# A change to a kernel

A Trainium2 kernel in raw Bass. Each change is traced through the code before it is run; then its result is given, and at the end why.

## The inputs

From the reference program:

~~~python
D_MODEL = 1024
BATCH = 1
SEQ = 256
DEPTH = 1
CHUNK = 64
EPS = 1e-6
GLA_HEADS = 4
GLA_DK = D_MODEL // 2
GLA_DV = D_MODEL
GLA_HK = GLA_DK // GLA_HEADS
GLA_HV = GLA_DV // GLA_HEADS
GLA_GATE_RANK = 16
GLA_GATE_NORMALIZER = 16.0
SSM_EXPAND = 2
SSM_DINNER = SSM_EXPAND * D_MODEL
SSM_HEADDIM = 64
SSM_HEADS = SSM_DINNER // SSM_HEADDIM
SSM_GROUPS = 8
SSM_HPG = SSM_HEADS // SSM_GROUPS
SSM_DSTATE = 128
SSM_CONV = 4
SSM_CONV_DIM = SSM_DINNER + 2 * SSM_GROUPS * SSM_DSTATE
MOE_GROUPS = 4
MOE_EPG = 8
MOE_EXPERTS = MOE_GROUPS * MOE_EPG
MOE_TOPK = 2
MOE_DFF = 256
N_BRANCH = 2
N_MOD = 6
IN_SIZES = (GLA_DK, GLA_DK, GLA_DV, GLA_DV, GLA_GATE_RANK, SSM_DINNER, SSM_CONV_DIM, SSM_HEADS, N_BRANCH * D_MODEL)
D_IN = GLA_DK + GLA_DK + GLA_DV + GLA_DV + GLA_GATE_RANK + SSM_DINNER + SSM_CONV_DIM + SSM_HEADS + N_BRANCH * D_MODEL
kernel_name = 'hybrid_gla_ssd_hmoe_adaln'
~~~

The reference program's inputs, by name, type and shape:

~~~text
x: float32 [1, 256, 1024]
c: float32 [1, 1024]
ada_w: float32 [1, 1024, 6144]
ada_b: float32 [1, 6144]
norm1_g: float32 [1, 1024]
w_in: float32 [1, 1024, 11312]
gla_w_gk2: float32 [1, 16, 512]
gla_b_gk: float32 [1, 512]
gla_norm_g: float32 [1, 256]
conv_w: float32 [1, 4, 4096]
conv_b: float32 [1, 4096]
dt_bias: float32 [1, 32]
a_log: float32 [1, 32]
d_skip: float32 [1, 32]
ssm_norm_g: float32 [1, 2048]
w_oa: float32 [1, 1024, 1024]
w_ob: float32 [1, 2048, 1024]
w_out: float32 [1, 1024, 1024]
norm2_g: float32 [1, 1024]
router_group_w: float32 [1, 1024, 4]
router_group_b: float32 [1, 4]
router_expert_w: float32 [1, 1024, 32]
router_expert_b: float32 [1, 32]
expert_w1: float32 [1, 4, 8, 1024, 256]
expert_w3: float32 [1, 4, 8, 1024, 256]
expert_w2: float32 [1, 4, 8, 256, 1024]
final_norm_g: float32 [1024]
~~~

## The kernel

This version passes the check below. Parts that the changes do not touch are left out, as marked.

~~~python
from contextlib import ExitStack
import concourse.bass as bass
import numpy as np
from concourse import mybir
F32, F32R, I32 = mybir.dt.float32, mybir.dt.float32r, mybir.dt.int32
ALU = mybir.AluOpType
ACT = mybir.ActivationFunctionType
AX_X = mybir.AxisListType.X
P = 128
T = 256
TT = T // P
D = 1024
KD = D // P
CH = 64
# ... lines 15 to 18 left out
DI = SH * SP_
CONV_CH, TAPS = DI + 2 * SG * NS, 4
E, EG, FF = 32, 8, 256
# ... lines 22 to 27 stand in the diff
OFF = {}
_at = 0
for _n, _w in (("q", 512), ("k", 512), ("v", 1024), ("g", 1024), ("gk", RANK), ("z", DI), ("xbc", CONV_CH),
               ("dt", SH), ("gate", 2 * D)):
    OFF[_n] = _at
    _at += _w
# ... lines 34 to 48 stand in the diff
BLOCKS += [(_n, i) for _n in ("oa", "ob", "out") for i in range(2)]
PIECES = []
for _n, _i in BLOCKS:
# ... lines 52 to 57 stand in the diff
TOKEN_MAJOR = ("k", "v", "g", "z", "out")
# ... lines 59 to 66 stand in the diff
        PLAN += [("tr", _i - 1, 0), ("tr", _i - 1, 1)]
    if ("xbc", _i - 1) in ADA_AFTER:
        PLAN += [("adc", ADA_AFTER["xbc", _i - 1])]
    if ("xbc", _i) in ADA_AFTER:
        PLAN += [("ada", ADA_AFTER["xbc", _i])]
PLAN += [("unit", "k", 0), ("ada", 7), "acum", ("gklin", 0), ("gklin", 1)]
PLAN += [("unit", "q", 0), ("adc", 7), ("ada", 8), ("gsuf", 0), ("gsuf", 1), "gdec"]
for _i in range(2):
    PLAN += [("unit", "v", _i), ("adc", 8 + _i), ("ada", 9 + _i)] + [("arow", _i, j) for j in range(4)]
PLAN += [("cb", 0), ("cb", 1)]
for _i in range(2):
    PLAN += [("unit", "g", _i), ("adc", 10 + _i)] + [("ada", 11)] * (_i == 0) + [("gU", c, hp) for c in (2 * _i, 2 * _i + 1) for hp in range(2)]
for _i in range(5):
# ... lines 80 to 82 left out
    else:
        PLAN += [("U", _i - 1, c) for c in range(3)] + [(n, _i - 1, t) for n in ("off", "diag") for t in range(TT)]
PLAN += [("unit", "gate", 1)] + [("oaT", i) for i in range(4)]
for _i in range(2):
    PLAN += [("unit", "gate", 2 + _i)] + [("gtb", w, h) for w in (2 * _i, 2 * _i + 1) for h in range(2)]
PLAN += [("unit", "oa", 0)] + [("obT", i) for i in range(8)] + [("unit", "oa", 1)]
PLAN += [("unit", n, i) for n in ("ob", "out") for i in range(2)]
# ... lines 90 to 95 stand in the diff
    if _n[0] == "unit":
        for _h in range(2):
            _at += 2 if _n[1] == "ob" else 1
            PIECES_OF[_n[1:], _h] = _at
    PIECES_OF[_n] = _at
def trunk(nc, x, final_norm_g, x_t, params, pieces, small_w, gk2_rows, router_w, expert_pieces, out):
    with ExitStack() as ctx:
        def sb(name, *dims):
            return ctx.enter_context(nc.sbuf_tensor(name, [P, *dims], F32))
        rounded = {}
        def sb2(name, *dims):
            with nc.sbuf_tensor(name, [P, *dims], F32) as plain:
                pass
            rounded[name] = ctx.enter_context(nc.sbuf_tensor(name + "_rounded", [P, *dims], F32R))
            return plain
        def sem(name):
            return ctx.enter_context(nc.semaphore(name))
# ... lines 113 to 120 stand in the diff
        r_xs = sb2("r_xs", 4096)
        r_bt = sb2("r_bt", 2048)
        r_ct = sb2("r_ct", 2048)
        r_btm = sb2("r_btm", 2048)
        r_lm = sb2("r_lm", 4096)
        r_st = sb2("r_st", 4096)
        r_pv = sb2("r_pv", 3, 512)
        def view(region, pattern, **kw):
            return region[:].rearrange(pattern, **kw)
# ... lines 130 to 133 left out
        xT = r_xs[:, 0:2048].rearrange("p (k t) -> p k t", k=KD)
        x_sqT = r_lm[:, 0:2048].rearrange("p (k t) -> p k t", k=KD)
        norm_m, norm_y, norm_s = (r_lm[:, 2048 + i * T:2048 + (i + 1) * T] for i in range(3))
# ... lines 137 to 140 left out
        u_cv = r_lm[:, 0:1024].rearrange("p (b a t) -> p b a t", b=2, a=2)
# ... lines 142 to 158 left out
        h_parts = rounded["hT"][:], as_k("x_sb")
# ... lines 160 to 165 left out
        gt1b = view(r_k, "p d -> p d")
        gt2b = view(r_q, "p d -> p d")
        s2b, sh2b = r_ct[:, 0:D], r_ct[:, D:2 * D]
        diag = r_pv[:, 0:2, :]
        m_tmp = r_pv[:, 2, :]
        h2 = view(r_v, "p (t d) -> p t d", t=TT)
# ... lines 172 to 178 stand in the diff
        fng = r_k[:, 0:D]
        sq_d = r_lm[:, 0:D]
        sq_end = r_xs[:, 0:D]
        pickS = rounded["r_pv"][:, 0:2, :].rearrange("p b (t e r) -> p b t e r", t=TT, e=4)
        hsel = view(r_lm, "p (b k e r) -> p b k e r", b=2, k=KD, e=4)
        x_rows = r_lm[:, 0:KD * W].rearrange("p (k r) -> p k r", k=KD)
        hid = r_pv[:, 2, 0:2 * P].rearrange("p (b f) -> p b f", b=2)
        hidT = r_pv[:, 2, 2 * P:4 * P].rearrange("p (b f) -> p b f", b=2)
# ... lines 187 to 192 stand in the diff
        late = {}
        at = 0
        for name, dims in (("wr", (KD, 36)), ("rb", (36,)), ("lg", (TT, 36)), ("rt", (24, TT, 8)), ("rt4", (TT, 4, EG)),
# ... lines 196 to 209 left out
        jt = r_k[:, 0:3 * JOBS * E].rearrange("p (a b) -> p a b", b=E)
        jobs_i = late["ints"][:, 0:JOBS + 1].bitcast(I32)
        rows_i = late["ints"][:, 12:16].bitcast(I32)
        sq = sb("sq", 256)
# ... lines 214 to 221 stand in the diff
        mod = sb("mod", 48)
        st = sb("st", 16)
        dtb = sb("dtb", 5, TT, SH)
        dt, dA, acum, eacum, dend = (dtb[:, i] for i in range(5))
        dt_abs = sb("dt_abs", TT, SH)
        cdec = sb("cdec", NC, SH)
        gdec = sb("gdec", GH, NC)
# ... lines 229 to 235 stand in the diff
            sem(n) for n in ("hi_ok lo_ok half_read ob_read ada_read h_full h_hi m_full m_hi ob_hi oa_hi "
                             "h_lo").split())
        bank_full = [sem(f"bank_full{i}") for i in range(8)]
        bank_free = [sem(f"bank_free{i}") for i in range(8)]
        y_stored = [sem(f"y_stored{i}") for i in range(4)]
        pick_ok, sel_full, sel_taken, up_full, silu_up, hid_ok, turned, hid_back, down_full, y_out = (
            sem(n) for n in "pick_ok sel_full sel_taken up_full silu_up hid_ok turned hid_back down_full y_out".split())
        (jobs_ok, x_free, x_loaded, x_pick, x_sel, x_taken, x_up, x_silu, x_hid, x_turned, x_back, x_down, x_out, x_stored, moe_done,
         rows_ok, y_sum, rows_zeroed) = (sem(n) for n in (
# ... lines 245 to 251 stand in the diff
        (x_sq, c_done, sm_done, a_exp, dt_sp, dA_done, ones_done, conv_step, conv_done,
         silu_done, gk_in, gk_l, gk_done, kdec_done, eac_done, rhs_done, L_done, gO_sq, xdd_done, skip_done,
         y_done, y_sq, ob_done, diag_done, x2_sq, x2n_done, rt_in, rt_e, rt_in2, rt_e2, mask_ok,
         x3_sq, fin_done, out_done) = (
            sem(n) for n in (
                "x_sq c_done sm_done a_exp dt_sp dA_done ones_done conv_step conv_done silu_done "
# ... lines 258 to 263 left out
        def mix_wait(eng, name):
            bank, b, turn = mix(name)
            eng.wait_ge(bank_full[b], turn + 1)
# ... lines 267 to 269 left out
        def mix_taken(eng, name):
            _, b, turn = mix(name)
            eng.wait_ge(bank_free[b], turn + 1)
# ... lines 273 to 275 left out
        def unit_wait(eng, name, half):
            bank, b, turn = unit(name, half)
            eng.wait_ge(bank_full[b], turn + 1)
            return bank
        def unit_used(name, half):
            return bank_free[unit(name, half)[1]]
        def unit_taken(eng, name, half):
            _, b, turn = unit(name, half)
            eng.wait_ge(bank_free[b], turn + 1)
        def piece_used(eng, p_):
            kind, i, h, r = p_
            if kind == "ada":
                if h:
                    mix_wait(eng, ("ada", i))
                else:
                    eng.wait_ge(ada_read, ADA_ORDER.index(i) + 1)
            elif p_ in HALVES:
                eng.wait_ge(half_read, HALVES.index(p_) + 1)
            elif p_ in OB_FIRST:
                eng.wait_ge(ob_read, OB_FIRST.index(p_) + 1)
# ... lines 296 to 311 stand in the diff
            return par[:, PAR[name][0] + i:PAR[name][0] + i + n]
        def heads(ap):
            return ap.rearrange("p (h q) -> p h q", q=SP_)
        def over(ap, n):
# ... lines 316 to 336 stand in the diff
                if p_ == ("out", 1, 1, 0):
                    for h in range(2):
                        unit_taken(sp, ("oa", 1), h)
                    sp.dma_start(r_btm[:, 0:KD * 36 + 36], router_w).then_inc(s_wr, 16)
            mix_wait(sp, ("obT", 7))
            load_moe(0)
            load_moe(1)
            for h in range(2):
                unit_wait(sp, ("oa", 1), h)
            load_moe(2)
            for h in range(2):
                unit_wait(sp, ("ob", 1), h)
            load_moe(3)
            load_moe(4)
# ... lines 351 to 361 stand in the diff
            mix_wait(sp, "router")
            load_moe(15)
            for j in range(MOE_SLOTS, 3 * E):
                e, part = divmod(j - MOE_SLOTS, 3)
                sp.wait_ge(down_full if part == 2 else up_full, e + 1)
                load_moe(j)
            for k in range(4):
                sp.wait_ge(y_stored[k], 32 * (E // 4))
            sp.wait_ge(jobs_ok, 1)
            sp.wait_ge(rows_zeroed, 16 * (JOBS * W // P))
            sp.sem_inc(x_free, 1)
            extra = sp.value_load(jobs_i[0:1, JOBS:JOBS + 1], min_val=0, max_val=JOBS)
            with sp.If(extra > 0):
                with sp.Fori(1, extra + 1) as j:
                    sp.wait_ge(x_free, j)
                    e = sp.value_load(jobs_i[0:1, bass.ds(j - 1, 1)], min_val=0, max_val=E - 1)
                    for h in range(3):
                        sp.dma_start(moe_slots[h], expert_pieces[e * 3 + h]).then_inc(x_loaded, 16)
                    sp.wait_ge(x_out, j)
                    for h in range(2):
                        sp.dma_start(y_rows[bass.ds(j * W + (E - 1) * W, W), h * CW:(h + 1) * CW],
                                     y_row[h * W:(h + 1) * W, 0]).then_inc(x_stored, 16)
                    sp.wait_ge(x_stored, j * 32)
                    sp.sem_inc(x_free, 1)
            sp.sem_inc(moe_done, 1)
            for t in range(TT):
                sp.wait_ge(fin_done, t + 1)
                sp.dma_start(out[0, t * P:(t + 1) * P, :], x_sb[:, t]).then_inc(out_done, 16)
            sp.wait_ge(out_done, 16 * TT)
        @block.gpsimd
        def _(pool):
            n = [0]
            def link(ins):
# ... lines 395 to 401 stand in the diff
            pool.wait_ge(s_par, 16)
            for i in range(4):
# ... lines 404 to 423 left out
            pool.dma_start(fng, final_norm_g.partition_broadcast(P)).then_inc(s_fng, 16)
# ... lines 425 to 433 left out
        def _(act):
            n = [0]
            def link(ins):
                n[0] += 1
                ins.then_inc(s_act, 1)
                act.wait_ge(s_act, n[0])
            split = [0]
            def before(name):
                split_to(min(PIECES_OF[name] + AHEAD, len(SPLITS)))
            def split_to(count):
                while split[0] < count:
                    p_ = SPLITS[split[0]]
                    split[0] += 1
                    loaded(act, p_)
                    n_split = SPLIT_AT[p_]
                    if n_split >= HIGHS:
                        piece_used(act, SPLITS[n_split - HIGHS])
                    nc.scalar.copy(high_of(p_), slot_of(p_)).then_inc(hi_ok, 1)
# ... lines 452 to 458 stand in the diff
                if n_ >= 2:
                    mix_wait(act, ("adc", ADA_ORDER[n_ - 2]))
                nc.scalar.copy(ada_sum[:, n_ % 2], bank[:]).then_inc(mix_used(("ada", i)), 1)
# ... lines 462 to 470 stand in the diff
                    nc.scalar.copy(h_parts[0][:, 2 * i:2 * i + 2], h_f[:, 2 * i:2 * i + 2]).then_inc(h_hi, 1)
            def silu_out(g):
# ... lines 473 to 481 left out
            for i in range(8):
                for half in range(2):
                    g = 2 * i + half
                    before((("xbc", i), half))
# ... lines 486 to 493 stand in the diff
                    before("small")
                    nc.scalar.activation(rows[:, 1, :], rows[:, 1, :], ACT.Exp).then_inc(a_exp, 1)
# ... lines 496 to 498 left out
                if 1 <= i <= 6:
                    for t in range(TT):
# ... lines 501 to 503 left out
                        nc.scalar.copy(dst, bank[:]).then_inc(mix_used(("tr", i - 1, t)), 1)
# ... lines 505 to 507 left out
            for t in range(TT):
                before((("k", 0), t))
                bank = unit_wait(act, ("k", 0), t)
                nc.scalar.copy(k_tm[:, t], bank[:]).then_inc(unit_used(("k", 0), t), 1)
# ... lines 512 to 532 left out
            for h in range(2):
                before((("q", 0), h))
                bank = unit_wait(act, ("q", 0), h)
                nc.scalar.mul(qT[:, 2 * h:2 * h + 2].rearrange("p h t -> p (h t)"), bank[:], HK ** -0.5).then_inc(
                    unit_used(("q", 0), h), 1)
            for i in range(2):
                for t in range(TT):
                    before((("v", i), t))
                    bank = unit_wait(act, ("v", i), t)
                    nc.scalar.copy(v_tm[:, t, i * CW:(i + 1) * CW], bank[:]).then_inc(unit_used(("v", i), t), 1)
# ... lines 543 to 548 left out
            for i in range(2):
                for t in range(TT):
                    before((("g", i), t))
                    bank = unit_wait(act, ("g", i), t)
                    nc.scalar.activation(g_sb[:, t, i * CW:(i + 1) * CW], bank[:], ACT.Silu).then_inc(
# ... lines 554 to 577 left out
            for i in range(4):
                for t in range(TT):
                    before((("z", i), t))
                    bank = unit_wait(act, ("z", i), t)
# ... lines 582 to 587 left out
            for i in range(4):
                for h in range(2):
                    before((("gate", i), h))
                    bank = unit_wait(act, ("gate", i), h)
# ... lines 592 to 612 left out
            for i in range(4):
                before((("ob", i // 2), i % 2))
                act.wait_ge(m_full, i + 1)
                nc.scalar.copy(m_parts[0][:, 2 * i:2 * i + 2], mT[:, 2 * i:2 * i + 2]).then_inc(m_hi, 1)
# ... lines 617 to 629 left out
            for t in range(TT):
                act.wait_ge(x2n_done, t + 1)
                nc.scalar.copy(h2_parts[0][:, t], h2[:, t]).then_inc(h2_hi, 1)
# ... lines 633 to 636 left out
            def rows_of_quarter(m):
# ... lines 638 to 640 left out
                nc.scalar.copy(hsel[:, m // 4 % 2, 2 * (m % 4):2 * (m % 4) + 2].rearrange("p k e r -> p (k e r)"),
                               ps[4 + m % 4][:]).then_inc(sel_taken, 1)
            def silu_of(e):
# ... lines 644 to 646 left out
                nc.scalar.activation(hid_s[:, e % 2], ps[e % 2][:, 0:P], ACT.Silu).then_inc(silu_up, 1)
            def output(e):
# ... lines 649 to 651 left out
                nc.scalar.copy(y_row[:, e % 2], ps[2 + e % 2][:]).then_inc(y_out, 1)
                act.wait_ge(y_out, e + 1)
                for h in range(2):
                    act.dma_start(y_rows[e * W:(e + 1) * W, h * CW:(h + 1) * CW], y_row[h * W:(h + 1) * W, e % 2]).then_inc(
# ... lines 656 to 667 left out
            with act.If(extra > 0):
                with act.Fori(1, extra + 1) as j:
# ... lines 670 to 675 left out
                    nc.scalar.activation(hid_s[:, 0], ps[0][:, 0:P], ACT.Silu).then_inc(x_silu, 1)
                    act.wait_ge(x_down, j)
                    nc.scalar.copy(y_row[:, 0], ps[2][:]).then_inc(x_out, 1)
            for t in range(TT):
# ... lines 680 to 682 left out
                nc.scalar.activation(sq_end, x_sb[:, t], ACT.Square, accum_out=st[:, 4 + t:5 + t]).then_inc(x3_sq, 1)
        @block.vector
        def _(dve):
            n = [0]
            def link(ins):
                n[0] += 1
                ins.then_inc(s_dve, 1)
                dve.wait_ge(s_dve, n[0])
            def rstd(ap, width):
# ... lines 692 to 698 left out
                for step in range(3):
                    link(nc.vector.tensor_tensor(s, y, y, ALU.mult))
                    link(nc.vector.scalar_tensor_tensor(s, s, -0.5, m, ALU.mult, ALU.mult))
# ... lines 702 to 708 stand in the diff
                    nc.vector.tensor_tensor(low_of(p_), slot_of(p_), high_of(p_).bitcast(F32), ALU.subtract).then_inc(
                        lo_ok, 1)
            def modulation_out(i):
                if i >= 4:
                    before(("adc", i))
                bank = mix_wait(dve, ("adc", i))
                nc.vector.scalar_tensor_tensor(mod[:, 4 * i:4 * i + 4], bank[:, 0:4], 1.0 / 32, col("ada_b", 4 * i, 4), ALU.mult,
                                               ALU.add).then_inc(mix_used(("adc", i)), 1)
# ... lines 717 to 722 left out
            link(nc.vector.tensor_scalar(norm_y.bitcast(I32), norm_s.bitcast(I32), -1.0, float(0x5F3759DF), ALU.mult, ALU.add))
            for step in range(3):
                link(nc.vector.tensor_tensor(norm_s, norm_y, norm_y, ALU.mult))
# ... lines 726 to 735 stand in the diff
                ks = slice(8 + 4 * n_, 12 + 4 * n_)
                link(nc.vector.scalar_tensor_tensor(mod[:, ks], mod[:, ks], 1.0, col("norm1", 4 * n_, 4), ALU.add, ALU.mult))
                for k in range(4 * n_, 4 * n_ + 4):
                    nc.vector.tensor_scalar(h_f[:, k], xT[:, k], mod[:, 8 + k:9 + k], mod[:, k:k + 1], ALU.mult,
                                            ALU.add).then_inc(h_full, 1)
                for i in (2 * n_, 2 * n_ + 1):
                    dve.wait_ge(h_hi, i + 1)
# ... lines 743 to 748 stand in the diff
                dve.wait_ge(ones_done, 1)
                nc.vector.tensor_copy(gkT[0:RANK, :], bank[0:RANK, 0:T])
                nc.vector.tensor_tensor(dt, bank[:, T:T + TT * SH].rearrange("p (t h) -> p t h", t=TT),
                                        rows[:, 0:1, :].to_broadcast([P, TT, SH]), ALU.add).then_inc(mix_used("small"), 1)
# ... lines 753 to 760 left out
            for g in range(16):
# ... lines 762 to 786 left out
                if g % 2 == 0 and ("xbc", g // 2 - 2) in ADA_AFTER:
                    modulation_out(ADA_AFTER["xbc", g // 2 - 2])
            modulation_out(6)
            before("acum")
            bank = mix_wait(dve, "acum")
            nc.vector.tensor_copy(acum, bank[:, 0:64].rearrange("p (t h) -> p t h", t=TT))
# ... lines 793 to 798 stand in the diff
                bank = mix_wait(dve, ("gklin", t))
                nc.vector.tensor_copy(gk_ls[:, t], bank[:]).then_inc(mix_used(("gklin", t)), 1)
# ... lines 801 to 904 left out
            for i in range(4):
                before(("oaT", i))
                mix_wait(dve, ("oaT", 3))
                bank, _, _ = mix(("oaT", i))
# ... lines 909 to 952 left out
            for name in ("oa", "ob"):
                for i in range(2):
                    for h in range(2):
                        before(((name, i), h))
                        bank = unit_wait(dve, (name, i), h)
# ... lines 958 to 970 left out
                        ins.then_inc(unit_used((name, i), h), 1)
                        unit_taken(dve, (name, i), h)
            dve.wait_ge(s_x, 16)
            for i in range(2):
                for t in range(TT):
                    before((("out", i), t))
                    bank = unit_wait(dve, ("out", i), t)
# ... lines 978 to 980 left out
                    ins.then_inc(unit_used(("out", i), t), 1)
# ... lines 982 to 996 left out
            dve.wait_ge(s_wr, 16)
            nc.vector.tensor_tensor(lg, bank[:, 0:TT * 36].rearrange("p (t n) -> p t n", t=TT),
                                    rb.unsqueeze(1).to_broadcast([P, TT, 36]), ALU.add).then_inc(mix_used("router"), 1)
# ... lines 1000 to 1030 left out
            nc.vector.tensor_tensor(mask.rearrange("p t (g e) -> p t g e", g=4), over(R[2][:, :, 0:4], EG),
                                    R[19].unsqueeze(2).to_broadcast([P, TT, 4, EG]), ALU.mult).then_inc(mask_ok, 1)
# ... lines 1033 to 1094 left out
            def hidden(e):
# ... lines 1096 to 1098 left out
                nc.vector.tensor_tensor(hid[:, e % 2], ps[e % 2][:, P:2 * P], hid_s[:, e % 2], ALU.mult).then_inc(hid_ok, 1)
            def hidden_turned(e):
# ... lines 1101 to 1103 left out
                nc.vector.tensor_copy(hidT[:, e % 2], ps[e % 2][:, 2 * P:3 * P]).then_inc(hid_back, 1)
# ... lines 1105 to 1121 left out
            with dve.If(extra > 0):
                with dve.Fori(1, extra + 1) as j:
# ... lines 1124 to 1127 left out
                    nc.vector.tensor_tensor(hid[:, 0], ps[0][:, P:2 * P], hid_s[:, 0], ALU.mult).then_inc(x_hid, 1)
                    dve.wait_ge(x_turned, j)
                    nc.vector.tensor_copy(hidT[:, 0], ps[0][:, 2 * P:3 * P]).then_inc(x_back, 1)
# ... lines 1131 to 1137 left out
            dve.wait_ge(s_fng, 16)
# ... lines 1139 to 1144 left out
        def _(pe):
# ... lines 1146 to 1150 left out
            def full(name):
                return bank_full[mix(name)[1]]
            def mm(o, l, r, start=True, stop=True):
# ... lines 1154 to 1161 stand in the diff
                    loaded(pe, p_)
                    for k in range(KD):
# ... lines 1164 to 1169 stand in the diff
                for m in range(4):
                    ins = mm(bank[:, m:m + 1], ada_sum[:, ADA_ORDER.index(i) % 2, m * P:(m + 1) * P], ones[:, 0:1])
                ins.then_inc(full(("adc", i)), 1)
            def split_product(o, l, r, start, stop):
                for n_, (a_, b_) in enumerate(((0, 0), (0, 1), (1, 0))):
                    ins = mm(o, l[a_], r[b_], start and n_ == 0, stop and n_ == 2)
                return ins
            def parts(p_):
                pe.wait_ge(lo_ok, SPLIT_AT[p_] + 1)
                return high_of(p_), low_of(p_)
            def bank_of(u, half):
                bank, b, turn = unit(u, half)
                if turn:
                    pe.wait_ge(bank_free[b], turn)
                return bank, bank_full[b]
# ... lines 1185 to 1202 stand in the diff
                for half in range(2):
                    w = parts((*u, half, 0))
                    for t in range(TT):
                        bank, done = bank_of(u, t)
                        for k in range(KD):
# ... lines 1208 to 1211 left out
                        if half:
                            ins.then_inc(done, 1)
# ... lines 1214 to 1217 left out
            def transposed(name, pieces, rows=P):
                bank = begin(name)
                at = 0
                for src in pieces:
# ... lines 1222 to 1239 stand in the diff
                    pe.wait_ge(s_small, 32)
                    bank = begin("small")
                    for k in range(KD):
                        mm(bank[0:RANK, 0:T], wsm[:, k, 0:RANK], h_f[:, k], k == 0, k == KD - 1)
                    for t in range(TT):
                        for k in range(KD):
                            ins = mm(bank[:, T + t * SH:T + (t + 1) * SH], h_f[:, k, t * P:(t + 1) * P], wsm[:, k, RANK:], k == 0,
# ... lines 1247 to 1252 stand in the diff
                        transposed(("tr", i - 1, t), [src[:, m, t * P:(t + 1) * P] for m in range(4)])
                if ("xbc", i - 1) in ADA_AFTER:
                    modulation_columns(ADA_AFTER["xbc", i - 1])
                if ("xbc", i) in ADA_AFTER:
                    modulation(ADA_AFTER["xbc", i])
# ... lines 1258 to 1267 left out
            for t in range(TT):
                mm(begin(("gklin", t))[:], gkT[:, t * P:(t + 1) * P], wgk2).then_inc(full(("gklin", t)), 1)
# ... lines 1270 to 1273 left out
            for t in range(TT):
                mm(begin(("gsuf", t))[:], after, gk_ls[:, t]).then_inc(full(("gsuf", t)), 1)
# ... lines 1276 to 1281 left out
            def rows_of_sums(t):
                pe.wait_ge(rhs_done, t + 1)
                for j in range(4):
                    mm(begin(("arow", t, j))[:], same, rhsL[:, 8 * j:8 * j + 8]).then_inc(full(("arow", t, j)), 1)
# ... lines 1286 to 1372 left out
            for i in range(4):
# ... lines 1374 to 1383 left out
                if i >= 2:
                    for w in (2 * i - 4, 2 * i - 3):
                        for h in range(2):
                            pe.wait_ge(diag_done, 2 * w + h + 1)
                            mm(begin(("gtb", w, h))[:], ones, diag[:, h]).then_inc(full(("gtb", w, h)), 1)
# ... lines 1389 to 1411 left out
            pe.wait_ge(s_wr, 16)
# ... lines 1413 to 1424 left out
            mm(bank[:, 2 * E:3 * E], ones, mask[:, 1], False, True).then_inc(full("pos"), 1)
# ... lines 1426 to 1436 left out
            def up(halves, bank, rows_, done):
# ... lines 1438 to 1440 left out
                ins.then_inc(done, 1)
            def down(w2, hidden_, bank, done):
# ... lines 1443 to 1446 left out
                ins.then_inc(done, 1)
# ... lines 1448 to 1466 left out
            def turn_of(e):
                pe.wait_ge(hid_ok, e + 1)
                nc.tensor.transpose(ps[e % 2][:, 2 * P:3 * P], hid[:, e % 2], ident).then_inc(turned, 1)
# ... lines 1470 to 1488 left out
            with pe.If(extra > 0):
                with pe.Fori(1, extra + 1) as j:
# ... lines 1491 to 1496 left out
                    nc.tensor.transpose(ps[0][:, 2 * P:3 * P], hid[:, 0], ident).then_inc(x_turned, 1)
                    pe.wait_ge(x_back, j)
                    down(down_w(2), hidT[:, 0], ps[2], x_down)
def by_partition(w):
    return np.ascontiguousarray(w.reshape(-1, P, w.shape[-1]).transpose(1, 0, 2))
# ... lines 1502 to 1509 stand in the diff
    small = np.concatenate([w_in[:, OFF["gk"]:OFF["gk"] + RANK], w_in[:, OFF["dt"]:OFF["dt"] + SH]], axis=1)
    experts = np.empty((3 * E, P, KD * HC), np.float32)
# ... lines 1512 to 1518 left out
    col = {n: inputs[n_][0].reshape(-1, P).T for n, n_ in (("conv_w", "conv_w"), ("conv_b", "conv_b"), ("ssm_g", "ssm_norm_g"),
                                                           ("norm1", "norm1_g"), ("norm2", "norm2_g"), ("ada_b", "ada_b"),
                                                           ("c", "c"), ("gla_g", "gla_norm_g"))}
    wide = lambda *rows: np.broadcast_to(np.concatenate([r[0] for r in rows])[None], (P, sum(r.shape[1] for r in rows)))
    col["rows"] = wide(inputs["dt_bias"], inputs["a_log"], inputs["d_skip"])
# ... lines 1524 to 1530 stand in the diff
    for name, (at, w) in PAR.items():
        params[:, at:at + w] = col[name] if name in col else const[name]
    router = np.concatenate([inputs["router_group_w"][0], inputs["router_expert_w"][0]], axis=1)
    router_b = wide(inputs["router_group_b"], inputs["router_expert_b"])
    return {"x": inputs["x"], "final_norm_g": inputs["final_norm_g"], "x_t": by_partition(inputs["x"][0].T), "params": params,
# ... lines 1536 to 1552 left out
~~~

## The check

Each version is built for the chip and then run in the instruction-level simulator with its race detector on. The run must end, and the outputs must be finite and agree with the reference within bounds. A version can fail by a data race, a semaphore race, a deadlock, NaN or inf, wrong values, a read of memory that it has not written, or a refusal by the build. The simulator fills memory that was never written with NaN and refuses most reads of bytes that still belong to an earlier tile. The race detector takes semaphore waits and drains, with what follows from them, as order. Queue order serves between TensorE's matmuls and transposes, except in the row-tile case below; on another engine it does not order a compute instruction's write after an earlier compute instruction's read, whatever the distance. It also counts as data races, when nothing orders them, two engines on one PSUM bank and 32-partition quadrant, reads included; two matmuls from different row tiles of one tiling mode into one bank and quadrant; and two Pool instructions in which different Q7 cores both read or both write the same 16 partitions, the cores being counted from each operand's start partition. A wait on an engine's compute instruction covers its earlier compute instructions. Most reads of SBUF or PSUM bytes last written under another tensor's name are refused, padding included.

## Change 1, to the kernel above

~~~diff
--- before.py
+++ after.py
@@ -22,6 +22,7 @@
 CW, HC = 512, 256
 SLOTS, LOADS, HIGHS = 8, 5, 3
 AHEAD = 2
+WARM = 24
 W = 64
 MOE_SLOTS = 16
 JOBS = 2 * T // W
@@ -34,15 +35,16 @@
 PAR, _at = {}, 0
 for _n, _w in (("conv_w", 128), ("conv_b", 32), ("ssm_g", 16), ("norm1", 8), ("norm2", 8), ("ada_b", 48), ("c", 8), ("gla_g", 2),
                ("rows", 3 * SH), ("ident", P), ("same", P), ("upto", P), ("after", P), ("earlier", P), ("upto1", CH),
-               ("inch", 2 * P), ("ones", P), ("count", W + 1), ("w_down", 8)):
+               ("inch", 2 * P), ("count", W + 1), ("w_down", 8)):
     PAR[_n] = _at, _w
     _at += _w
 NPAR = _at
+NCOL = PAR["ident"][0]
 ADA_AFTER = {("xbc", 2): 4, ("xbc", 4): 5, ("xbc", 6): 6, ("k", 0): 7, ("q", 0): 8, ("v", 0): 9, ("v", 1): 10,
              ("g", 0): 11}
 ADA_FIRST = [2, 0, 3, 1]
 ADA_ORDER = ADA_FIRST + list(range(4, 12))
-BLOCKS = [("ada", i) for i in ADA_FIRST]
+BLOCKS = []
 for _b in [("xbc", i) for i in range(8)] + [("k", 0), ("q", 0), ("v", 0), ("v", 1), ("g", 0), ("g", 1)]:
     BLOCKS += [_b] + ([("ada", ADA_AFTER[_b])] if _b in ADA_AFTER else [])
 BLOCKS += [(_n, i) for _n in ("z", "gate") for i in range(4)]
@@ -52,6 +54,7 @@
     for _h in range(2):
         PIECES += [(_n, _i, _h, r) for r in range(2 if _n == "ob" else 1)]
 PIECE_AT = {p_: i for i, p_ in enumerate(PIECES)}
+EARLY = [("ada", i, h, 0) for i in ADA_FIRST for h in range(2)]
 SPLITS = [p_ for p_ in PIECES if p_[0] != "ada"]
 SPLIT_AT = {p_: i for i, p_ in enumerate(SPLITS)}
 UNITS = [b_ for b_ in BLOCKS if b_[0] != "ada"]
@@ -59,8 +62,7 @@
 HALVES = [p_ for p_ in SPLITS if p_[0] in TOKEN_MAJOR and p_[2] == 0]
 OB_FIRST = [p_ for p_ in SPLITS if p_[0] == "ob" and p_[3] == 0]
 PLAN = ["sumsq"]
-for _i in range(0, 4, 2):
-    PLAN += [(n, b) for n in ("ada", "adc") for b in ADA_FIRST[_i:_i + 2]]
+PLAN += [(n, b) for n in ("ada", "adc") for b in ADA_FIRST[:2]] + [(n, b) for b in ADA_FIRST[2:] for n in ("ada", "adc")]
 for _i in range(8):
     PLAN += [("unit", "xbc", _i)] + ["small"] * (_i == 0)
     if 1 <= _i <= 6:
@@ -90,6 +92,8 @@
 PLAN += [("x2T", i) for i in range(4)] + ["router", "pos"]
 MIX = [n for n in PLAN if n[0] != "unit"]
 MIX_AT = {n: i for i, n in enumerate(MIX)}
+RING_FREED = [(_i, _p) for _p in PIECES[-LOADS:] for _i in (
+    [PIECE_AT[_p] % LOADS] + [LOADS + SPLIT_AT[_p] % HIGHS] * (_p in SPLITS[-HIGHS:]))]
 PIECES_OF = {}
 _at = 0
 for _n in PLAN:
@@ -113,8 +117,8 @@
         ring = sb2("ring", SLOTS, KD, HC)
         x_sb = sb2("x_sb", TT, D)
         hT = sb2("hT", KD, T)
-        r_k = sb("r_k", 1024)
-        r_q = sb("r_q", 1024)
+        r_kq = sb("r_kq", 2048)
+        r_k, r_q = r_kq[:, 0:1024], r_kq[:, 1024:2048]
         r_v = sb2("r_v", 2048)
         g_sb = sb2("g_sb", TT, D)
         r_z = sb2("r_z", 4096)
@@ -172,7 +176,7 @@
         h2_parts = rounded["r_ct"][:].rearrange("p (t d) -> p t d", t=TT), rounded["r_v"][:].rearrange(
             "p (t d) -> p t d", t=TT)
         moe_slots = [r_z[:, 0:2048], r_z[:, 2048:4096], view(g_sb, "p t d -> p (t d)"), r_xs[:, 0:2048], r_xs[:, 2048:4096],
-                     r_st[:, 2048:4096]] + [ring[:, i].rearrange("p k n -> p (k n)") for i in (0, 4, 1, 5, 2, 6, 3, 7)] + [
+                     r_st[:, 2048:4096]] + [ring[:, i].rearrange("p k n -> p (k n)") for i, _ in RING_FREED] + [
                      r_bt[:], view(hT, "p k t -> p (k t)")]
         up_half = lambda s_: moe_slots[s_].rearrange("p (k n) -> p k n", k=KD)
         down_w = lambda s_: moe_slots[s_].rearrange("p (f d) -> p f d", f=2)
@@ -187,6 +191,9 @@
         y_row = r_st[:, 0:2 * CW].rearrange("p (b d) -> p b d", b=2)
         y_two = view(r_lm, "p (t c d) -> p t c d", t=TT, c=2)
         wsm = r_z[:, 2304:2304 + KD * (RANK + SH)].rearrange("p (k n) -> p k n", k=KD)
+        early_at = [view(r_v, "p d -> p d"), view(g_sb, "p t d -> p (t d)"), view(r_ct, "p d -> p d"), view(r_btm, "p d -> p d"),
+                    view(r_bt, "p d -> p d"), r_st[:, 0:2048], r_xs[:, 2048:4096], view(r_kq, "p d -> p d")]
+        early_at = [v.rearrange("p (k n) -> p k n", k=KD) for v in early_at]
         gkT, wgk2 = r_z[0:RANK + 1, 2688:2688 + T], r_z[0:RANK + 1, 2944:2944 + 512]
         gk_ls = g_sb[:, 1]
         gk_ls = gk_ls.rearrange("p (t d) -> p t d", t=TT)
@@ -214,8 +221,10 @@
         hid_s = sq[:].rearrange("p (b f) -> p b f", b=2)
         newton = sb("newton", 3, 16)
         par = sb("par", NPAR)
-        ident, same, upto, after, earlier, ones, upto1, count, w_down = (
-            par[:, PAR[n][0]:PAR[n][0] + PAR[n][1]] for n in "ident same upto after earlier ones upto1 count w_down".split())
+        ones_sb = sb("ones", P)
+        ones = ones_sb[:]
+        ident, same, upto, after, earlier, upto1, count, w_down = (
+            par[:, PAR[n][0]:PAR[n][0] + PAR[n][1]] for n in "ident same upto after earlier upto1 count w_down".split())
         count0, count1 = count[:, 0:W], count[:, 1:W + 1]
         inch = par[:, PAR["inch"][0]:PAR["inch"][0] + 2 * P].rearrange("p (a b) -> p a b", a=2)
         rows = par[:, PAR["rows"][0]:PAR["rows"][0] + 3 * SH].rearrange("p (a b) -> p a b", a=3)
@@ -229,7 +238,9 @@
         gss = sb("gss", 1, TT, GH)
         sss = sb("sss", 1, TT, SG)
         ps = [ctx.enter_context(nc.psum_tensor(f"ps{i}", [P, 512], F32)) for i in range(8)]
-        slot_full = [sem(f"slot_full{i}") for i in range(SLOTS)]
+        first_unit = ps[0][:, 0:T], ps[2][:, 0:T]
+        slot_full = [sem(f"slot_full{i}") for i in range(LOADS)]
+        early_full = [sem(f"early_full{i}") for i in range(len(EARLY))]
         h2_hi, h2_lo = sem("h2_hi"), sem("h2_lo")
         moe_full = [sem(f"moe_full{i}") for i in range(MOE_SLOTS)]
         hi_ok, lo_ok, half_read, ob_read, ada_read, h_full, h_hi, m_full, m_hi, ob_hi, oa_hi, h_lo = (
@@ -245,7 +256,7 @@
             "jobs_ok x_free x_loaded x_pick x_sel x_taken x_up x_silu x_hid x_turned x_back x_down x_out x_stored moe_done "
             "rows_ok y_sum rows_zeroed").split())
         y_two_ok = [sem(f"y_two_ok{t}") for t in range(TT)]
-        s_xT, s_x, s_small, s_par, s_wr, s_fng = (sem(n) for n in ("s_xT", "s_x", "s_small", "s_par", "s_wr", "s_fng"))
+        s_xT, s_x, s_small, s_par, s_const, s_ones, s_wr, s_fng = (sem(n) for n in "s_xT s_x s_small s_par s_const s_ones s_wr s_fng".split())
         s_pool = sem("s_pool_chain")
         s_dve = sem("s_dve_chain")
         s_act = sem("s_act_chain")
@@ -296,16 +307,19 @@
             else:
                 unit_wait(eng, (kind, i), h)
         def slot_at(n):
-            return n if n < SLOTS else n % LOADS
+            return n % LOADS
         def slot_of(p_):
-            return ring[:, slot_at(PIECE_AT[p_])]
+            return early_at[EARLY.index(p_)] if p_ in EARLY else ring[:, slot_at(PIECE_AT[p_])]
         def low_of(p_):
             return rounded["ring"][:, PIECE_AT[p_] % LOADS]
         def high_of(p_):
             return rounded["ring"][:, LOADS + SPLIT_AT[p_] % HIGHS]
         def loaded(eng, p_):
-            n = PIECE_AT[p_]
-            eng.wait_ge(slot_full[slot_at(n)], 16 if n < SLOTS else 16 * ((n + 2) // LOADS))
+            if p_ in EARLY:
+                eng.wait_ge(early_full[EARLY.index(p_)], 16)
+            else:
+                n = PIECE_AT[p_]
+                eng.wait_ge(slot_full[slot_at(n)], 16 * (n // LOADS + 1))
         def moe_loaded(eng, j):
             eng.wait_ge(moe_full[j % MOE_SLOTS], 16 * (j // MOE_SLOTS + 1))
         def col(name, i=0, n=1):
@@ -316,21 +330,27 @@
             return ap.unsqueeze(len(ap.shape)).to_broadcast([*ap.shape, n])
         y_rows = nc.dram_tensor("y_rows", [(E + JOBS) * W, D], F32, kind="Internal").ap()
         def piece_src(p_):
-            return pieces[PIECE_AT[p_]]
+            return pieces[EARLY.index(p_) if p_ in EARLY else len(EARLY) + PIECE_AT[p_]]
         block = ctx.enter_context(nc.Block())
         @block.sync
         def _(sp):
-            sp.dma_start(par[:], params).then_inc(s_par, 16)
+            sp.dma_start(par[:, 0:NCOL], params[:, 0:NCOL]).then_inc(s_par, 16)
             sp.dma_start(xT, x_t).then_inc(s_xT, 16)
+            for n, p_ in enumerate(EARLY[:4]):
+                sp.dma_start(slot_of(p_), piece_src(p_)).then_inc(early_full[n], 16)
+            sp.dma_start(slot_of(PIECES[0]), piece_src(PIECES[0])).then_inc(slot_full[0], 16)
+            for n, p_ in enumerate(EARLY[4:]):
+                sp.dma_start(slot_of(p_), piece_src(p_)).then_inc(early_full[4 + n], 16)
             def load_moe(j):
                 sp.dma_start(moe_slots[j % MOE_SLOTS], expert_pieces[j]).then_inc(moe_full[j % MOE_SLOTS], 16)
-            for n, p_ in enumerate(PIECES):
-                if n >= SLOTS:
-                    piece_used(sp, PIECES[n - LOADS if n - LOADS >= SLOTS else n % LOADS])
+            for n, p_ in list(enumerate(PIECES))[1:]:
+                if n >= LOADS:
+                    piece_used(sp, PIECES[n - LOADS])
                 sp.dma_start(slot_of(p_), piece_src(p_)).then_inc(slot_full[slot_at(n)], 16)
-                if p_ == ("ada", 1, 1, 0):
+                if n == 1:
                     sp.dma_start(wsm, small_w).then_inc(s_small, 16)
                     sp.dma_start(wgk2, gk2_rows).then_inc(s_small, 16)
+                    sp.dma_start(par[:, NCOL:], params[:, NCOL:]).then_inc(s_const, 16)
                 if p_ == ("oa", 1, 1, 0):
                     unit_wait(sp, ("gate", 3), 1)
                     sp.dma_start(x_sb[:], x[0].rearrange("(t p) d -> p t d", p=P)).then_inc(s_x, 16)
@@ -351,11 +371,9 @@
             for h in range(2):
                 unit_taken(sp, ("ob", 1), h)
             load_moe(5)
-            for u in range(4):
-                piece_used(sp, PIECES[u - LOADS])
-                piece_used(sp, SPLITS[u - HIGHS])
-                load_moe(6 + 2 * u)
-                load_moe(7 + 2 * u)
+            for n, (_, p_) in enumerate(RING_FREED):
+                piece_used(sp, p_)
+                load_moe(6 + n)
             for t in range(TT):
                 unit_wait(sp, ("out", 1), t)
             load_moe(14)
@@ -395,7 +413,9 @@
                 n[0] += 1
                 ins.then_inc(s_pool, 1)
                 pool.wait_ge(s_pool, n[0])
+            nc.gpsimd.memset(ones, 1.0).then_inc(s_ones, 1)
             link(nc.gpsimd.memset(zeros, 0.0))
+            unit_wait(pool, ("xbc", 0), 1)
             for i in range(JOBS * W // P):
                 pool.dma_start(y_rows[E * W + i * P:E * W + (i + 1) * P, :], zeros).then_inc(rows_zeroed, 16)
             pool.wait_ge(eac_done, 1)
@@ -452,7 +472,8 @@
             act.wait_ge(s_par, 16)
             nc.scalar.activation(c_wide, over(col("c", 0, 8), 32), ACT.Silu).then_inc(c_done, 1)
             act.wait_ge(s_xT, 16)
-            nc.scalar.activation(x_sqT, xT, ACT.Square).then_inc(x_sq, 1)
+            for h in range(2):
+                nc.scalar.activation(x_sqT[:, 4 * h:4 * h + 4], xT[:, 4 * h:4 * h + 4], ACT.Square).then_inc(x_sq, 1)
             def ada_out(i):
                 bank = mix_wait(act, ("ada", i))
                 n_ = ADA_ORDER.index(i)
@@ -462,9 +483,7 @@
             for n_ in range(2):
                 for i in ADA_FIRST[2 * n_:2 * n_ + 2]:
                     ada_out(i)
-                if n_:
-                    for p_ in (("ada", i, h, 0) for i in ADA_FIRST for h in range(2)):
-                        piece_used(act, p_)
+                if n_ == 0:
                     split_to(1)
                 for i in (2 * n_, 2 * n_ + 1):
                     act.wait_ge(h_full, 2 * i + 2)
@@ -486,8 +505,13 @@
                     bank = unit_wait(act, ("xbc", i), half)
                     if g >= 2:
                         act.wait_ge(conv_done, g - 1)
-                    nc.scalar.copy(u_cv[:, g % 2].rearrange("p a t -> p (a t)"), bank[:]).then_inc(
-                        unit_used(("xbc", i), half), 1)
+                    if g == 0:
+                        for a in range(2):
+                            ins = nc.scalar.copy(u_cv[:, 0, a], first_unit[a])
+                        ins.then_inc(unit_used(("xbc", 0), 0), 1)
+                    else:
+                        nc.scalar.copy(u_cv[:, g % 2].rearrange("p a t -> p (a t)"), bank[:]).then_inc(
+                            unit_used(("xbc", i), half), 1)
                     if g:
                         conv_silu(g - 1)
                 if i == 0:
@@ -702,7 +726,9 @@
                     link(nc.vector.scalar_tensor_tensor(y if step < 2 else ap, s, 1.5, y, ALU.add, ALU.mult))
             split = [0]
             def before(name):
-                while split[0] < min(PIECES_OF[name] + AHEAD, len(SPLITS)):
+                split_to(min(PIECES_OF[name] + AHEAD, len(SPLITS)))
+            def split_to(count):
+                while split[0] < count:
                     p_ = SPLITS[split[0]]
                     split[0] += 1
                     dve.wait_ge(hi_ok, split[0])
@@ -726,10 +752,11 @@
                 link(nc.vector.scalar_tensor_tensor(norm_s, norm_s, -0.5, norm_m, ALU.mult, ALU.mult))
                 link(nc.vector.scalar_tensor_tensor(norm_y, norm_s, 1.5, norm_y, ALU.add, ALU.mult))
             dve.wait_ge(s_xT, 16)
-            dve.wait_ge(x_sq, 1)
+            dve.wait_ge(x_sq, 2)
             dve.wait_ge(s_par, 16)
-            link(nc.vector.tensor_tensor(xT, xT, norm_y.unsqueeze(1).to_broadcast([P, KD, T]), ALU.mult))
             for n_ in range(2):
+                link(nc.vector.tensor_tensor(xT[:, 4 * n_:4 * n_ + 4], xT[:, 4 * n_:4 * n_ + 4],
+                                             norm_y.unsqueeze(1).to_broadcast([P, 4, T]), ALU.mult))
                 for i in ADA_FIRST[2 * n_:2 * n_ + 2]:
                     modulation_out(i)
                     mix_taken(dve, ("adc", i))
@@ -743,6 +770,8 @@
                     ks = slice(2 * i, 2 * i + 2)
                     nc.vector.tensor_tensor(h_parts[1][:, ks], h_f[:, ks], h_parts[0][:, ks].bitcast(F32), ALU.subtract
                                             ).then_inc(h_lo, 1)
+                if n_ == 0:
+                    split_to(1)
             def small_out():
                 before("small")
                 bank = mix_wait(dve, "small")
@@ -793,6 +822,7 @@
             nc.vector.tensor_copy(dend, bank[:, 64:128].rearrange("p (t h) -> p t h", t=TT))
             nc.vector.tensor_copy(cdec[:].rearrange("p c h -> p (c h)"), bank[:, 128:256]).then_inc(mix_used("acum"), 1)
             mix_taken(dve, "acum")
+            dve.wait_ge(s_const, 16)
             dve.wait_ge(rows_zeroed, 16 * (JOBS * W // P))
             for t in range(TT):
                 before(("gklin", t))
@@ -1154,8 +1184,8 @@
                 return nc.tensor.matmul(o, l, r, start=start, stop=stop)
             def keep_clock(n):
                 for _ in range(n):
-                    mm(ps[0][:, 0:P], ident, ident)
-            def modulation(i):
+                    mm(ps[3][:, 0:P], ones, ones)
+            def modulation(i, then_keep=0):
                 bank = begin(("ada", i))
                 for h in range(2):
                     p_ = ("ada", i, h, 0)
@@ -1164,6 +1194,7 @@
                         j = k % 4 * 32
                         ins = mm(bank[j:j + 32, h * HC:(h + 1) * HC], c_wide[:, k], slot_of(p_)[:, k], k < 4, k >= 4)
                     ins.then_inc(full(("ada", i)) if h else ada_read, 1)
+                    keep_clock(then_keep)
             def modulation_columns(i):
                 mix_taken(pe, ("ada", i))
                 bank = begin(("adc", i))
@@ -1185,18 +1216,39 @@
             def channel_major(u, src):
                 n_r = 2 if u[0] == "ob" else 1
                 for half in range(2):
+                    if u == ("xbc", 0) and half == 0:
+                        second_half_of_first_unit()
+                        continue
+                    if u == ("xbc", 1) and half == 0:
+                        unit_taken(pe, ("xbc", 0), 0)
                     bank, done = bank_of(u, half)
                     for a in range(2):
                         for r in range(n_r):
                             w = parts((*u, half, r))
                             for k in range(KD):
-                                if u == ("xbc", 0) and half == a == 0 and k % 2 == 0:
-                                    pe.wait_ge(h_lo, k // 2 + 1)
                                 ins = split_product(bank[:, a * T:(a + 1) * T], [v[:, k, a * P:(a + 1) * P] for v in w],
                                                     [v[:, r * KD + k] for v in src], r == 0 and k == 0,
                                                     r == n_r - 1 and k == KD - 1)
                             if a == 1:
                                 ins.then_inc(done if r == n_r - 1 else ob_read, 1)
+            def first_half_of_first_unit():
+                w = parts(PIECES[0])
+                for a in range(2):
+                    for k in range(KD // 2):
+                        if a == 0 and k % 2 == 0:
+                            pe.wait_ge(h_lo, k // 2 + 1)
+                        split_product(first_unit[a], [v[:, k, a * P:(a + 1) * P] for v in w],
+                                      [v[:, k] for v in h_parts], k == 0, False)
+            def second_half_of_first_unit():
+                w = parts(PIECES[0])
+                for a in range(2):
+                    for k in range(KD // 2, KD):
+                        if a == 0 and k % 2 == 0:
+                            pe.wait_ge(h_lo, k // 2 + 1)
+                        ins = split_product(first_unit[a], [v[:, k, a * P:(a + 1) * P] for v in w],
+                                            [v[:, k] for v in h_parts], False, k == KD - 1)
+                _, done = bank_of(("xbc", 0), 0)
+                ins.then_inc(done, 1)
             def merged(k):
                 unit_taken(pe, ("ob", k // 4), k // 2 % 2)
             def token_major(u, src):
@@ -1222,18 +1274,25 @@
                     ins = nc.tensor.transpose(bank[:, at:at + P], src, ident)
                     at += P
                 ins.then_inc(full(name), 1)
-            pe.wait_ge(s_par, 16)
-            pe.wait_ge(x_sq, 1)
+            pe.wait_ge(s_ones, 1)
+            keep_clock(WARM)
             bank = begin("sumsq")
             for k in range(KD):
+                pe.wait_ge(x_sq, k // 4 + 1)
                 ins = mm(bank[:, 0:T], ones, x_sqT[:, k], k == 0, k == KD - 1)
             ins.then_inc(full("sumsq"), 1)
             pe.wait_ge(c_done, 1)
-            for n_ in range(2):
-                for i in ADA_FIRST[2 * n_:2 * n_ + 2]:
-                    modulation(i)
-                for i in ADA_FIRST[2 * n_:2 * n_ + 2]:
-                    modulation_columns(i)
+            for i in ADA_FIRST[:2]:
+                modulation(i, 6)
+            for i in ADA_FIRST[:2]:
+                modulation_columns(i)
+            keep_clock(8)
+            modulation(ADA_FIRST[2], 4)
+            modulation_columns(ADA_FIRST[2])
+            first_half_of_first_unit()
+            modulation(ADA_FIRST[3], 4)
+            modulation_columns(ADA_FIRST[3])
+            keep_clock(12)
             for i in range(8):
                 project(("xbc", i))
                 if i == 0:
@@ -1247,6 +1306,7 @@
                                      k == KD - 1)
                     ins.then_inc(full("small"), 1)
                 if 1 <= i <= 6:
+                    pe.wait_ge(s_const, 16)
                     pe.wait_ge(silu_done, 2 * i)
                     src = xsT[:, (i - 1) % 2] if i <= 4 else BT[:, 4 * (i - 5):4 * (i - 4)]
                     for t in range(TT):
@@ -1502,8 +1562,8 @@
 def packed(inputs):
     w_in = inputs["w_in"][0]
     of = {"ada": inputs["ada_w"][0], "oa": inputs["w_oa"][0], "ob": inputs["w_ob"][0], "out": inputs["w_out"][0]}
-    pieces = np.empty((len(PIECES), P, KD, HC), np.float32)
-    for n, (kind, i, h, r) in enumerate(PIECES):
+    pieces = np.empty((len(EARLY) + len(PIECES), P, KD, HC), np.float32)
+    for n, (kind, i, h, r) in enumerate(EARLY + PIECES):
         w, at = (of[kind], 0) if kind in of else (w_in, OFF[kind])
         at += i * CW + h * HC
         pieces[n] = by_partition(w[r * D:(r + 1) * D, at:at + HC])
@@ -1524,7 +1584,7 @@
     p_, n_ = np.arange(P)[:, None], np.arange(P)[None]
     chunk = p_ // CH == n_ // CH
     const = {"ident": p_ == n_, "same": chunk, "upto": chunk & (p_ <= n_), "after": chunk & (p_ > n_), "earlier": p_ < n_,
-             "upto1": p_ % CH <= n_[:, :CH], "ones": p_ >= 0 * n_,
+             "upto1": p_ % CH <= n_[:, :CH],
              "inch": np.concatenate([p_ // CH == a + 0 * n_ for a in range(2)], axis=1),
              "count": np.arange(W + 1)[None] + 0 * p_, "w_down": 8 - np.arange(8)[None] + 0 * p_}
     params = np.empty((P, NPAR), np.float32)
~~~

### Trace

1. Hunks in order.
 - `WARM = 24`.
 - `ones` leaves `PAR`; `NCOL` marks the start of `ident`.
 - `BLOCKS` starts empty, so the first eight ada pieces move to `EARLY`.
 - `PLAN` interleaves ada and adc for the last two blocks; `RING_FREED` is new.
 - `r_k` and `r_q` become slices of `r_kq`; `moe_slots` order changes.
 - `early_at` names eight 2048-word regions.
 - `ones_sb`, `first_unit` (`ps[0]`, `ps[2]`), `early_full`, `s_const` and `s_ones` are new.
 - `slot_at`, `slot_of`, `loaded`, `piece_src`, the SP loads and the expert loads change.
 - Pool sets `ones` and waits for ("xbc", 0) half 1.
 - ACT squares in two halves, drops its ada `piece_used` waits and copies the first unit from two banks.
 - DVE normalises in halves, splits piece 0 early and waits on `s_const`.
 - PE: `keep_clock` goes to `ps[3]`, the first unit is cut in two, prologue and waits change. Host packing follows.

2. Ring loads. `slot_at` is `n % 5`. Piece 0 is loaded before the loop into slot 0 and reaches 16 on `slot_full[0]`. The loop starts at n=1: slots 1 to 4 have no wait; n=5 waits for `piece_used(PIECES[0])`. Piece 5 is awaited at 16*(5//5+1)=32 and piece 75 at 16*16=256. Each semaphore has one transfer in flight, because use of the old piece implies it had landed. This closes.

3. High slots. ACT formerly waited for ada pieces because the ring's slots 5 to 7 held them. Now only `high_of` writes those slots until the expert loads, and early pieces lie elsewhere. The removed `piece_used(act, p_)` protected nothing that remains.

4. Expert loads. Pieces number 28 for xbc to g, 16 ada, 16 z and gate, 4 oa, 8 ob, 4 out: 76. The last five have slots 71%5=1, then 2, 3, 4, 0. There are 60 splits, so the last three have high slots 5, 6, 7. `RING_FREED` is slots 1, 2, 3, 5, 4, 6, 0, 7, eight entries, matching `moe_slots` 6 to 13. Slots 3 and 5 wait for ("out", 0, 1), slots 4 and 6 for ("out", 1, 0), slots 0 and 7 for the last piece. Each wait names the last reader of its slot, and none depends on an expert.

5. Early buffers. The eight DMAs write r_v, g_sb, r_ct, r_btm, r_bt, r_st 0:2048, r_xs 2048:4096 and r_kq, each with its own semaphore. `modulation` reads them on PE after `loaded`. Later writers of these regions, conv, k, q, v, g and state results among them, are all behind a unit on PE that follows `modulation(ADA_FIRST[3])`.

6. Do `zeros`, `ada_sum`, `c_wide` or `h_f` overlap an early buffer? Their definitions are left out. `zeros` deserves the question: DVE waits for `rows_zeroed` just before writing `gk_ls`, which is `g_sb[:, 1]`. The printed lines do not place it there, however. The new list takes only half of r_st and joins r_k with r_q, leaving r_st 2048:4096 free for such small buffers. No conflict is shown, but this remains the uncertain place.

7. `ones`. Pool's memset increments `s_ones`; PE waits on it before `keep_clock(WARM)`. The name and bytes are one tensor, P words, replacing P words in `par`. The memset of `zeros` after it still matches count 1 of `s_pool`. This closes.

8. Constants. `ident` onwards land at `s_const`. PE waits before the first `tr`; earlier matmuls use `ones`, `c_wide` and `wsm`. `rows` lies before NCOL, covered by `s_par`. DVE waits at gklin. Pool's later reads follow `eac_done`, which follows "acum", issued on PE after the wait. Closed.

9. Squares and normalising. ACT raises `x_sq` to 1 and 2. PE waits `k // 4 + 1`, giving 1 for k=0..3 and 2 for k=4..7. DVE waits for 2 before writing xT, so ACT's reads are over. `norm_y` must survive until the second half: it is r_lm 2304:2560, while `u_cv` takes 0:1024. The linked write of xT precedes the `h_f` reads.

10. Can the new PE order lock? PE: ada 2, 0, adc 2, 0, ada 3, adc 3, first half, ada 1, adc 1. `PLAN` has the same mix order. ACT: out 2, out 0, split piece 0, h_hi 1 and 2, out 3, out 1. DVE: adc 2, adc 0, h_full 4, h_lo 2, split piece 0, then adc 3. adc 3 on PE needs ACT's out 3, which needs h_full 4, which needs adc 2 and 0, already issued. The first half needs h_lo 2 and lo_ok 1, both delivered by DVE's first trip without adc 3. ada_out(3) also needs adc 2 full; ada_out(1) needs adc 0 full. No cycle exists.

11. Split first unit. For k=0 `start` is True in `ps[0]` and, separately, in `ps[2]`. The Trainium skill's PSUM page says a `first_mm` clears only its own bank in the written quadrants. The two halves use different banks, so k=4..7 with `start` False accumulate. The h_lo waits become 3 and 4, met in DVE's second trip.

12. Completion and reuse. The last matmul, into `ps[2]`, increments the unit's full semaphore; matmuls complete in program order per the TensorE page. ACT copies both banks and increments free on the second copy, covering the first. ("xbc", 1) half 0 adds `unit_taken(pe, ("xbc", 0), 0)`, guarding `ps[2]`; `ps[0]` returns for ("xbc", 2) through its ordinary wait. That placement fits units cycling over banks 0 to 3; the map itself is left out.

13. `keep_clock` in `ps[3]`. During the prologue only PE touches it, and nobody reads it; the first real user is ("xbc", 1) half 1 with a fresh start. Interleaved calls do not touch banks 0 and 2. Any older calls are in left-out lines and cannot be judged.

14. Pool's new `unit_wait` comes before the zeroing DMAs; no matmul before that unit needs `rows_zeroed`. DVE's wait for it is later. Host packing uses `EARLY + PIECES`, matching `piece_src`.

15. Forecast: every traced hand-over has a wait, and the riskiest new access is the accumulation over `ps[0]` and `ps[2]`, closed by the separate banks and the `unit_taken` before ("xbc", 1). The remaining doubt is an unseen overlap with an early buffer, which would be a data race. The version should pass.

Verdict before the run: it passes the check (chance of passing: 77 in 100).

### Result

The version passed the check.

## Why change 1 passed

A near version failed with a data race:

~~~text
RaceCondition: Single-core race (core 0)
WRITE(ring) without proper synchronization with prior op WRITE(ring_rounded) which is DVE instruction #469, but this WRITE is only synchronized with DVE instructions through #464. The current op is SDMA packets on HWDGE queue of SP (qSPDynamicHW) engines 0,1,2,3,4,5,6,7,8,9,10,11,12,13,14,15 (#97 on engine 0).
Prior Instruction I-2512 : DVE TensorTensor wait:S[hi_ok]>=60 out=[dt.float32r@ring_rounded_set:[[16384, 128], [1, 2048]]] in=[dt.float32@ring_set:[[16384, 128], [1, 2048]], dt.float32@ring_rounded_set+14336:[[16384, 128], [1, 2048]]] op=AluOpType.subtract  update:S[lo_ok]++1
[cut]
~~~

From that version to this one:

~~~diff
--- before.py
+++ after.py
@@ -93,4 +93,6 @@
 MIX = [n for n in PLAN if n[0] != "unit"]
 MIX_AT = {n: i for i, n in enumerate(MIX)}
+RING_FREED = [(_i, _p) for _p in PIECES[-LOADS:] for _i in (
+    [PIECE_AT[_p] % LOADS] + [LOADS + SPLIT_AT[_p] % HIGHS] * (_p in SPLITS[-HIGHS:]))]
 PIECES_OF = {}
 _at = 0
@@ -175,5 +177,5 @@
             "p (t d) -> p t d", t=TT)
         moe_slots = [r_z[:, 0:2048], r_z[:, 2048:4096], view(g_sb, "p t d -> p (t d)"), r_xs[:, 0:2048], r_xs[:, 2048:4096],
-                     r_st[:, 2048:4096]] + [ring[:, i].rearrange("p k n -> p (k n)") for i in (0, 4, 1, 5, 2, 6, 3, 7)] + [
+                     r_st[:, 2048:4096]] + [ring[:, i].rearrange("p k n -> p (k n)") for i, _ in RING_FREED] + [
                      r_bt[:], view(hT, "p k t -> p (k t)")]
         up_half = lambda s_: moe_slots[s_].rearrange("p (k n) -> p k n", k=KD)
@@ -370,9 +372,7 @@
                 unit_taken(sp, ("ob", 1), h)
             load_moe(5)
-            for u in range(4):
-                piece_used(sp, PIECES[u - LOADS])
-                piece_used(sp, SPLITS[u - HIGHS])
-                load_moe(6 + 2 * u)
-                load_moe(7 + 2 * u)
+            for n, (_, p_) in enumerate(RING_FREED):
+                piece_used(sp, p_)
+                load_moe(6 + n)
             for t in range(TT):
                 unit_wait(sp, ("out", 1), t)
~~~

The easiest place to break was handing ring slots to the expert loads. Moving eight ada pieces into `EARLY` cuts `PIECES` from 84 to 76, so the last five sit in slots 1, 2, 3, 4, 0.

The near version kept the list `(0, 4, 1, 5, 2, 6, 3, 7)`. At u = 0 its waits were for `PIECES[-5]` (piece 71) and `SPLITS[-3]` (piece 73), yet `load_moe(6)` wrote slot 0, home of piece 75. The message fits: the DVE subtract with `hi_ok>=60`, the last of 60 splits, writes `ring_rounded` slot 0 and reads the high slot at 14336 = 7 * 2048. The DMA covered DVE only through #464, not #469. That the DMA is `load_moe(6)` is likely, since the message names only a ring write.

In the starting kernel the same list was safe. Its last pieces, 79 to 83, sat in slots 4, 0, 1, 2, 3, and `SPLITS[-3]` was piece 81, so slots 4 and 0 were free at u = 0.

`RING_FREED` derives slot and piece together: 1, 2, 3, 5, 4, 6, 0, 7. Slots 0 and 7 come last, after `piece_used(sp, p_)` for piece 75. The deciding rule, from the code and the message, is that a slot's overwrite must wait for that slot's own last use.

The trace in hindsight. Step 4 decided it: it recounted 76 pieces and 60 splits, placed the last five pieces in their slots and matched each `RING_FREED` entry to the piece awaited. Step 6 rested on left-out definitions of `zeros`, `ada_sum`, `c_wide` and `h_f`; step 12 guessed the unit-to-bank map from its placement, and step 13 the first real user of `ps[3]`. The pass settles, for the checker, the open doubt about an overlap with an early buffer, as no race was reported. It says nothing about the chip.

To carry over. When a change removes entries from a list whose index modulo a ring size picks the slot, recount which slot each final entry holds, and check every hard-coded slot order that reuses the ring against the piece its wait names.
